# A change to a kernel

A Trainium2 kernel in raw Bass. Each change is traced through the code before it is run; then its result is given, and at the end why.

## The inputs

From the reference program:

~~~python
D_MODEL = 1024
BATCH = 1
SEQ = 1024
DEPTH = 1
CHUNK = 64
Q_BLOCK = 128
PLE_DIM = 256
DEEPNORM_ALPHA = (2 * DEPTH) ** 0.25
DEEPNORM_BETA = (8 * DEPTH) ** -0.25
LN_EPS = 1e-5
RMS_EPS = 1e-6
MIX_WIDTH = D_MODEL
HEAD_DIM = 64
POOL_WIDTH = MIX_WIDTH // 4
POOL_GROUPS = 4
POOL_GROUP_DIM = POOL_WIDTH // POOL_GROUPS
POOL_WINDOWS = (2, 4, 8, 16)
SSD_WIDTH = 3 * MIX_WIDTH // 8
SSD_HEADS = SSD_WIDTH // HEAD_DIM
SSD_GROUPS = 2
SSD_STATE = 128
SSD_CONV = 4
SSD_XBC_WIDTH = SSD_WIDTH + 2 * SSD_GROUPS * SSD_STATE
SB_WIDTH = MIX_WIDTH - POOL_WIDTH - SSD_WIDTH
SB_HEADS = SB_WIDTH // HEAD_DIM
COL_POOL = 0
COL_Z = COL_POOL + POOL_WIDTH
COL_XBC = COL_Z + SSD_WIDTH
COL_DT = COL_XBC + SSD_XBC_WIDTH
COL_Q = COL_DT + SSD_HEADS
COL_K = COL_Q + SB_WIDTH
COL_V = COL_K + SB_WIDTH
IN_COLS = COL_V + SB_WIDTH
D_FF = ((8 * D_MODEL // 3 + 255) // 256) * 256
FFN_CONV = 3
kernel_name = 'hybrid_pool_ssd_stickbreak_deepnorm_trunk'
_drawn_inputs = setup_inputs
def setup_inputs(seed: int = 0) -> dict:
    key = jax.random.key(seed)
    ks = jax.random.split(key, 26)
    def nrm(k, shape, scale):
        return jax.random.normal(k, shape, jnp.float32) * scale
    dt0 = jnp.exp(jax.random.uniform(ks[6], (DEPTH, SSD_HEADS), jnp.float32, np.log(1e-3), np.log(1e-1)))
    return {
        'x': nrm(ks[0], (BATCH, SEQ, D_MODEL), 1.0),
        'p': nrm(ks[1], (DEPTH, BATCH, SEQ, PLE_DIM), 1.0),
        'w_in': nrm(ks[2], (DEPTH, D_MODEL, IN_COLS), D_MODEL ** -0.5),
        'pool_w': nrm(ks[3], (DEPTH, POOL_GROUPS, POOL_GROUP_DIM, POOL_GROUP_DIM), POOL_GROUP_DIM ** -0.5),
        'pool_scale': 1.0 + nrm(ks[4], (DEPTH, POOL_WIDTH), 0.1),
        'ssd_conv_w': nrm(ks[5], (DEPTH, SSD_CONV, SSD_XBC_WIDTH), SSD_CONV ** -0.5),
        'ssd_conv_b': nrm(ks[7], (DEPTH, SSD_XBC_WIDTH), 0.01),
        'ssd_dt_bias': dt0 + jnp.log(-jnp.expm1(-dt0)),
        'ssd_a_log': jnp.log(jax.random.uniform(ks[8], (DEPTH, SSD_HEADS), jnp.float32, 1.0, 16.0)),
        'ssd_d': 1.0 + nrm(ks[9], (DEPTH, SSD_HEADS), 0.1),
        'ssd_norm_w': 1.0 + nrm(ks[10], (DEPTH, SSD_WIDTH), 0.05),
        'w_out': nrm(ks[11], (DEPTH, MIX_WIDTH, D_MODEL), MIX_WIDTH ** -0.5 * DEEPNORM_BETA),
        'ln1_g': 1.0 + nrm(ks[12], (DEPTH, D_MODEL), 0.05),
        'ln1_b': nrm(ks[13], (DEPTH, D_MODEL), 0.01),
        'ffn_w_up': nrm(ks[14], (DEPTH, D_MODEL, 2 * D_FF), D_MODEL ** -0.5),
        'ffn_conv_w': nrm(ks[15], (DEPTH, FFN_CONV, 2 * D_FF), FFN_CONV ** -0.5),
        'ffn_conv_b': nrm(ks[16], (DEPTH, 2 * D_FF), 0.01),
        'ffn_w_down': nrm(ks[17], (DEPTH, D_FF, D_MODEL), D_FF ** -0.5 * DEEPNORM_BETA),
        'ln2_g': 1.0 + nrm(ks[18], (DEPTH, D_MODEL), 0.05),
        'ln2_b': nrm(ks[19], (DEPTH, D_MODEL), 0.01),
        'ple_w_gate': nrm(ks[20], (DEPTH, D_MODEL, D_MODEL), D_MODEL ** -0.5),
        'ple_w_proj': nrm(ks[21], (DEPTH, PLE_DIM, D_MODEL), PLE_DIM ** -0.5 * DEEPNORM_BETA),
    }
def setup_inputs(seed=0):
    import zlib
    import numpy as np
    out = dict(_drawn_inputs(seed))
    spreads = {}
    factors = {'pool_scale': 2.836,
     'ssd_conv_b': 8.0,
     'ssd_d': 2.94,
     'ssd_norm_w': 3.986,
     'ln1_b': 5.434,
     'ffn_conv_b': 8.0,
     'ln2_b': 5.693}
    for name, (base, spread) in spreads.items():
        noise = np.random.default_rng([zlib.crc32(name.encode()), seed]).standard_normal(out[name].shape)
        drawn = base * np.exp(spread * noise) if base else spread * noise
        out[name] = __import__('jax').numpy.asarray(drawn.astype(out[name].dtype))
    for name, factor in factors.items():
        out[name] = (out[name] * factor).astype(out[name].dtype)
    return out
~~~

## The kernel

This version passes the check below. Parts that the changes do not touch are left out, as marked.

~~~python
from contextlib import ExitStack
import numpy as np
import concourse.bass as bass
from concourse import mybir
F32 = mybir.dt.float32
F32R = mybir.dt.float32r
I32 = mybir.dt.int32
SIGN = -2 ** 31
ALU = mybir.AluOpType
ACT = mybir.ActivationFunctionType
P = 128
D = 1024
S = 1024
HALF = 512
KT = D // P
MT = S // P
HEAD = 64
POOL_W = 256
SSD_W = 384
# ... lines 20 to 37 left out
COL_DT = COL_XBC + SSD_W + 4 * STATE
COL_Q = COL_DT + SSD_HEADS
COL_K = COL_Q + 384
COL_V = COL_K + 384
# ... lines 42 to 52 stand in the diff
FFN0 = len(UNITS)
UNITS += [("up", i) for i in range(4)]
UNIT = {u: n for n, u in enumerate(UNITS)}
RAWS = 2
RINGS = 3
RING_OF = {}
for _n, _u in enumerate(UNITS):
    if _u[0] in ("in", "gate", "up"):
        RING_OF[_n] = len(RING_OF)
# ... lines 62 to 67 left out
Z_AT = {PER_PAIR * g + t: MT * g + i for g in range(PAIRS) for i, t in enumerate(Z_TICKS)}
TURN_TICKS = (15, 16)
BANK_TASKS = sorted([(PER_PAIR * g + BLOCK_TICK[k] + 2 * k + 1 - kb, "weights", g, k, kb) for g in range(PAIRS)
                     for k in range(4) for kb in range(2 * k + 2)]
                    + [(PER_PAIR * g + t, "values", g + 1, h, 0) for g in range(PAIRS - 1)
                       for h, t in enumerate(TURN_TICKS)])
BANK_AT = {t[0]: i for i, t in enumerate(BANK_TASKS)}
# ... lines 75 to 80 left out
def z_block(n):
    return n // MT, MT - 1 - n % MT
def weight_column(b):
    return {7: 0, 6: 2048, 5: 3840, 4: 0, 3: 1280, 2: 2304, 1: 3072, 0: 3584}[b]
# ... lines 85 to 95 stand in the diff
    for h in range(2):
        pro.append(("turn", 0, h, p))
        p += 1
    by_step = []
    for g, window in enumerate(WINDOWS):
        pieces = []
        for i, name in enumerate(window):
# ... lines 103 to 109 left out
            if name == "C1":
                for hh in range(2):
                    pieces.append((("turn", PAIRS, hh, p), 0, 1))
                    p += 1
        cost = [1 if it[0] == "sums" else 2 if it[0] == "turn" else 4 if it[1] == "dt" else 6
# ... lines 115 to 128 left out
PROLOGUE, BY_STEP = projection_plan()
# ... lines 130 to 134 left out
for _s, _ps in enumerate(BY_STEP):
    for _it, _part, _parts in _ps:
        if _it[0] == "tile" and _it[2] == 0 and _part == 0:
            STARTS[IN_TILES.index(_it[1])] = _s
SPLIT_AT = {}
for _r in range(5, len(IN_TILES)):
    SPLIT_AT.setdefault(STARTS[_r - 2] + 1, []).append(_r)
def evacuated_at(*names):
    return 1 + max(s for s, d in enumerate(DONE_AT) for it in d if it[:2] in names)
# ... lines 144 to 148 left out
GATE_AT = [t[-1] + 1 for t in TAPS_AT]
for _name in H_TILES[7:10]:
    GATE_AT.append(max(evacuated_at(("tile", _name)) + 1, GATE_AT[-1] + 2))
MEAN_AT = [GATE_AT[5] + 3, GATE_AT[5] + 9]
# ... lines 153 to 158 stand in the diff
FULL = ([(o, 0) for o in OPERANDS] + [(d, 0) for d in (D0A, D1A, D0B, D1B)] + [(A22, 0)]
        + [(o, 1) for o in OPERANDS + (A22,)])
TAIL_OPS = ([(o, 0) for o in OPERANDS + (A22,)] + [(o, 1) for o in OPERANDS + (A22,)]
            + [(D0A, 0), (D1A, 0), (D0B, 1), (D1B, 1), (D0B, 0), (D1B, 0), (D0A, 1), (D1A, 1)])
TAIL_SLOT = {(D0A, 0): 0, (D1A, 0): 1, (D0B, 0): 2, (D1B, 0): 3, (D0A, 1): 4, (D1A, 1): 5}
PRODUCTS = {A11: 1, S1: 2, S2: 3, S3: 4, A12: 5, S4: 6, A22: 7}
LASTC = CHUNKS - 1
# ... lines 166 to 175 left out
BY_RING = {r: n for n, r in RING_OF.items()}
HI_ORDER = [(it[0], it[1], it[2]) for it in PROLOGUE + [i for d in DONE_AT for i in d]
# ... lines 178 to 192 left out
def build(nc, ctx, a, out):
# ... lines 194 to 202 left out
    def sem(name):
        return ctx.enter_context(nc.semaphore(name))
    raw = put("raw", [P, RAWS, D])
# ... lines 206 to 227 left out
    stage = over("x_stage", [P, KT, S], 0)
# ... lines 229 to 276 left out
    on = over("o_norm", [P, 4, D], 15)
    ps = ctx.enter_context(nc.psum_tensor("ps", [P, 8, HALF], F32))
    def two(i):
        return ps[:, 2 * i:2 * i + 2, :].rearrange("p b n -> p (b n)")
    def scores(hd):
        return two(1 + hd)
# ... lines 283 to 285 left out
    def table(name):
        return tab[:, TABLES.index(name), :]
    def param(name, i=0, n=1):
        c = PARAMS[name] + i
# ... lines 290 to 295 stand in the diff
    barrier = sem("barrier")
    p_full = sem("p_full")
    p_free = [sem("p_free%d" % i) for i in range(2)]
    qkv_hi = sem("qkv_hi")
# ... lines 300 to 324 left out
    y_norm, t_full, x1_done, x1_split = sem("y_norm"), sem("t_full"), sem("x1_done"), sem("x1_split")
    u_full, u_free, sig_done = sem("u_full"), sem("u_free"), sem("sig_done")
    t_made, t_hi, t_lo, n1_read = sem("t_made"), sem("t_hi"), sem("t_lo"), sem("n1_read")
# ... lines 328 to 339 left out
    def wait_evacuated(eng, p):
        eng.wait_ge(p_free[p % 2], p // 2 + 1)
    def bank_of(p):
        return ps[:, p if p < 4 else p % 2, :]
    def unit_place(n, lo):
        kind, i = UNITS[n]
        if kind == "x":
            return (xl if lo else xh)[:, i, :]
        if kind == "out":
            return (ol if lo else oh)[i][:, :]
        if kind == "p":
            return (pl if lo else ph)[:, i, :]
        if kind == "proj":
            return (pwl if lo else pwh)[:, i, :]
        return (wl if lo else wh)[:, RING_OF[n] % RINGS, :]
    def wait_ring_free(eng, n):
        if n not in RING_OF or RING_OF[n] < RINGS:
            return
        kind, i = UNITS[BY_RING[RING_OF[n] - RINGS]]
        if kind == "in":
            eng.wait_ge(p_full, PLACE[(IN_TILES[i], 1)] + 1)
        elif kind == "gate":
            eng.wait_ge(u_full, ple_item("gate", i) + 1)
# ... lines 363 to 382 stand in the diff
        s_ = TAIL_SLOT[(o, pp)] if c == LASTC and o not in PRODUCTS else (position(c, o, pp) + 4) % 6
        return (wl if lo else wh)[:, s_ // 2, s_ % 2 * HALF:(s_ % 2 + 1) * HALF]
    def op_raw(c, o, pp):
        if c == LASTC and pp and o not in PRODUCTS:
            return raw[:, raw_a if o in (D0A, D0B) else raw_b, (slice(0, HALF) if o in (D0A, D1A) else slice(HALF, D))]
        return {A11: raw[:, raw_a, 0:HALF], A12: raw[:, raw_a, HALF:D], A22: raw[:, raw_b, HALF:D],
                S1: t0[:, :], S3: t0[:, :], S2: t1, S4: t1,
                D0A: dn_raw[:, 0, :], D0B: dn_raw[:, 0, :], D1A: dn_raw[:, 1, :], D1B: dn_raw[:, 1, :]}[o]
    def wait_op_raw(eng, c, o, pp, it):
        pair = 2 * (c - 1) + pp
        if c == LASTC and pp and o not in PRODUCTS:
            r = raw_a if o in (D0A, D0B) else raw_b
            eng.wait_ge(raw_in[r], 16 * (loads_before[r] + 2 * LASTC + 1))
        elif o in (A11, A12):
            eng.wait_ge(raw_in[raw_a], 16 * (loads_before[raw_a] + pair + 1) + 32 * it)
        elif o == A22:
            eng.wait_ge(raw_in[raw_b], 16 * (loads_before[raw_b] + pair + 1) + 32 * it)
        elif o in (S1, S2, S3, S4):
# ... lines 401 to 403 left out
    def wait_op_place(eng, c, o, pp, it):
# ... lines 405 to 410 left out
        if c == 1 and q < 0:
            eng.wait_ge(u_full, 2 * KT + {0: 3, 1: 3, 2: 4, 3: 4, 4: 2, 5: 2}[q + 6])
# ... lines 413 to 419 left out
    def op_hi(c, o, pp, it=0):
        wait_op_raw(nc.scalar, c, o, pp, it)
        wait_op_place(nc.scalar, c, o, pp, it)
        nc.scalar.activation(op_place(c, o, pp, False), op_raw(c, o, pp), ACT.Copy).then_inc(op_hi_done, 1)
    def op_lo(c, o, pp, it=0):
        nc.vector.wait_ge(op_hi_done, lo_count(c, o, pp) + 18 * it)
        nc.vector.tensor_tensor(op_place(c, o, pp, True), op_raw(c, o, pp), op_place(c, o, pp, False).bitcast(F32),
                                ALU.subtract).then_inc(op_lo_done, 1)
# ... lines 428 to 436 left out
    def _(eng):
        def unit_source(n):
            kind, i = UNITS[n]
# ... lines 440 to 452 stand in the diff
        eng.dma_start(par[:, :], a["params"]).then_inc(const_in, 16)
        eng.dma_start(pool_w[:, :, :].rearrange("p t n -> p (t n)"), a["pool_w"]).then_inc(const_in, 16)
        for n in range(UNIT[("in", 2)], UNIT[("out", OUT_ORDER[-1])] + 1):
            load(n)
        eng.wait_ge(hg_done, 3)
        for m in range(MT):
# ... lines 459 to 461 left out
            if m == 0:
                load(UNIT[("gate", 0)])
                load(UNIT[("gate", 1)])
        for n in range(UNIT[("p", 0)], FFN0 + 4):
            load(n)
        def load_up(c, pp, r, it=0):
            i = 4 * c + 2 * pp + r
            eng.dma_start(raw[:, (raw_b if r else raw_a), :], a["u_up"][i + 4 * it]
                          ).then_inc(raw_in[raw_b if r else raw_a], 16)
        def load_down(c, o, it=0):
# ... lines 472 to 474 left out
        eng.wait_ge(split_done, FFN0 + 3)
        load_up(1, 0, 0)
        eng.wait_ge(split_done, FFN0 + 4)
# ... lines 478 to 497 left out
        for i, (o, r) in enumerate(((S4, raw_a), (A22, raw_b))):
            eng.wait_ge(op_lo_done, lo_count(LASTC, o, 1))
            eng.dma_start(raw[:, r, :], a["u_down"][2 * LASTC + i]).then_inc(raw_in[r], 16)
# ... lines 501 to 518 left out
    def _(eng):
# ... lines 520 to 524 left out
        def piece(it, part, parts):
            kind, name, h, p = it
            bank = bank_of(p)
            if part == 0 and p >= 4:
                wait_evacuated(eng, p - 2 if p >= 6 else p - 4)
            if kind == "tile":
                i = IN_TILES.index(name)
                n = UNIT[("in", i)]
                slot = RING_OF[n] % RINGS
                if part == 0 and h == 0:
                    eng.wait_ge(split_done, n + 1)
                for kt in range(part * KT // parts, (part + 1) * KT // parts):
                    c = slice(kt * P, (kt + 1) * P)
                    s_ = slice(h * HALF, (h + 1) * HALF)
                    if name == "dt":
                        mm(bank, wh[:, slot, c], xh[:, kt, s_], start=kt == 0, stop=False)
                        last = mm(bank, wh[:, slot, c], xl[:, kt, s_], start=False, stop=kt == KT - 1)
                    else:
                        last = three(bank, wh[:, slot, c], wl[:, slot, c], xh[:, kt, s_], xl[:, kt, s_],
                                     kt == 0, kt == KT - 1)
            elif kind == "turn":
                for hh_ in range(2):
                    wait_evacuated(eng, PLACE[(TURNED[name], hh_)])
                src = dtt if TURNED[name] == "dt" else vt[0]
                for j in range(4):
                    last = nc.tensor.transpose(bank[:, j * P:(j + 1) * P], src[:, (4 * h + j) * P:(4 * h + j + 1) * P],
                                               table("ident"))
            else:
                eng.wait_ge(dt_v, 2)
                mm(bank[:, 0:DTN], table("tri_le"), sm[:, 5, :], start=True, stop=True)
                last = mm(bank[:, 64:64 + DTN], table("ones"), sm[:, 5, :], start=True, stop=True)
            if part == parts - 1:
                last.then_inc(p_full, 1)
        def z_scores(n):
# ... lines 559 to 565 left out
            s_, qc = g % 2, slice(b * P, (b + 1) * P)
# ... lines 567 to 594 left out
        def values(i):
# ... lines 596 to 602 left out
                    wait_evacuated(eng, PLACE[("turn0", h)])
            for hd in range(2):
                c = slice(2 * hd * P + (P if first else 0), (2 * hd + 2) * P)
                last = mm(ps[:, 7, c], vn[g % 2][:, kb, :], un[:, c], start=first and hd == 0, stop=True,
# ... lines 607 to 628 stand in the diff
                turn_weights(BANK_AT[t])
            elif t in BANK_AT:
                turn_values(BANK_AT[t])
            for pc in (BY_STEP[t] if t < NTICK else []):
                piece(*pc)
        meet(eng, 1)
        def bank_pair(name):
# ... lines 636 to 638 left out
            elif before:
                eng.wait_ge(d_free[pair], before)
            return two(pair)
        def turn(dst, src):
# ... lines 643 to 646 left out
        def out_rows(m, kts):
# ... lines 648 to 652 left out
            for kt in kts:
                eng.wait_ge(split_done, UNIT[("out", kt)] + 1)
# ... lines 655 to 663 left out
        for name in TASKS:
# ... lines 665 to 721 left out
            elif kind == "po":
                for h in range(2):
                    s_ = slice(h * HALF, (h + 1) * HALF)
                    last = mm(dst[:, s_], pool_w[:, i, :], ht[:, 10 + i, s_], start=True, stop=True)
            elif kind == "rm":
                for j in range(3):
# ... lines 728 to 730 left out
                    for h in range(2):
                        s_ = slice(h * HALF, (h + 1) * HALF)
                        last = mm(dst[:, s_], table("rms_%d" % j), cv[:, 3 + j, s_], start=j == 0, stop=j == 2)
            elif kind == "sp":
                for h in range(2):
                    s_ = slice(h * HALF, (h + 1) * HALF)
                    if i == 0:
                        eng.wait_ge(rms_done, h + 1)
                    last = mm(dst[:, s_], table("from_last" if i else "from_first"), tmp[:, s_],
                              start=True, stop=True)
            last.then_inc(d_full, 1)
        for kt in OUT_ORDER[5:]:
# ... lines 743 to 746 left out
        def back(m):
# ... lines 748 to 750 left out
            dst = two(2 + m % 2)
            for kt in range(KT):
                last = turn(dst[:, kt * P:(kt + 1) * P], yn[:, m % 2, kt * P:(kt + 1) * P])
            last.then_inc(t_full, 1)
        for m in range(2, MT):
            eng.wait_ge(y_read, m - 1)
# ... lines 757 to 775 stand in the diff
            c = slice(j * P, (j + 1) * P)
            for h in range(2):
                s_ = slice(h * HALF, (h + 1) * HALF)
                for i in range(PLE_TILES):
                    last = three(dst[:, s_], pwh[:, i, c], pwl[:, i, c], ph[:, i, s_], pl[:, i, s_],
# ... lines 781 to 793 stand in the diff
            proj_item(j)
        for j in range(2, KT):
            if j == 2:
                eng.wait_ge(u_free, 1)
            else:
                eng.wait_ge(sig_done, j)
            gate_item(j)
            eng.wait_ge(u_free, 2 * j - 1)
            proj_item(j)
        def first_up(t):
            n = FFN0 + t
            dst, slot = up_row(t // 2, t % 2), RING_OF[n] % RINGS
            if t == 1:
                eng.wait_ge(sig_done, KT)
# ... lines 808 to 815 stand in the diff
            bank, t_h, t_l = {
                A11: (x, mh[:, 0:4, first], ml[:, 0:4, first]), S1: (x + 1, t1h, t1l), S2: (y + 1, t2h, t2l),
                S3: (y, mh[:, 0:4, second], ml[:, 0:4, second]), A12: (x, mh[:, 4:8, first], ml[:, 4:8, first]),
# ... lines 819 to 822 left out
            for kt in range(4):
                k = slice(kt * P, (kt + 1) * P)
# ... lines 825 to 829 left out
        def down(c, k, it=0):
            j, h = k // 2, k % 2
            s_, jc = slice(h * HALF, (h + 1) * HALF), slice(j % 4 * P, (j % 4 + 1) * P)
# ... lines 833 to 843 left out
        def last_down(q, jp, k):
            pp, i = divmod(k, 2)
            h_h, h_l = (h2h, h2l) if pp else (hh, hl)
            s_ = slice(q * QUARTER, (q + 1) * QUARTER)
# ... lines 848 to 857 left out
        def even(c, it=0):
# ... lines 859 to 872 left out
        def even_last(c, it=0):
            eng.wait_ge(combined, 10 * (c - 1) + 3 + 10 * it)
            product(c, A22, 0, it)
        def odd(c, it=0):
# ... lines 877 to 894 left out
        def chunk(c, it=0):
# ... lines 896 to 902 left out
        def turn_back(m, halves=(0, 1)):
# ... lines 904 to 949 left out
    def _(eng):
        act = nc.scalar.activation
        def evacuate(it):
            kind, name, h, p = it
            if kind == "sums":
                return
            eng.wait_ge(p_full, p + 1)
            bank = bank_of(p)
            s_ = slice(h * HALF, (h + 1) * HALF)
            if kind == "turn":
                dst = dtt[:, s_] if name == 3 else vn[0][:, 4 * h:4 * h + 4, :].rearrange("p m n -> p (m n)")
                act(dst, bank, ACT.Copy).then_inc(p_free[p % 2], 1)
            elif name in H_TILES:
                if name == "z2":
                    eng.wait_ge(dt_v, 1)
                if name in ("z0", "z1"):
                    eng.wait_ge(pooled, 2)
                if name in ("p0", "p1"):
                    eng.wait_ge(av_done, 2 * TASKS_A_PAIR)
                act(ht[:, H_TILES.index(name), s_], bank, ACT.Copy).then_inc(p_free[p % 2], 1)
            elif name in TURNED:
                g = TURNED.index(name)
                if name == "v2":
                    eng.wait_ge(av_done, TASKS_A_PAIR)
                dst = dtt if name == "dt" else vt[g % 2]
                act(dst[:, s_], bank, ACT.Copy).then_inc(p_free[p % 2], 1)
# ... lines 976 to 982 stand in the diff
        hi(UNIT[("in", 2)])
        for it in PROLOGUE[:4]:
            evacuate(it)
        hi(UNIT[("in", 3)])
        hi(UNIT[("in", 4)])
        for it in PROLOGUE[4:]:
            evacuate(it)
        def sticks(n, hd):
            _, b = z_block(n)
            keys = (b + 1) * P
            z = scores(hd)[:, 0:keys]
            if hd == 0:
# ... lines 995 to 997 left out
        def outputs(g, k):
            eng.wait_ge(av_done, TASKS_A_PAIR * g + sum(2 * j + 2 for j in range(k, 4)))
            q = slice(2 * k * P, (2 * k + 2) * P)
            act(sb[0:HEAD, g, q], ps[0:HEAD, 7, 0:2 * P], ACT.Copy)
            act(sb[HEAD:P, g, q], ps[HEAD:P, 7, 2 * P:4 * P], ACT.Copy).then_inc(o_out, 1)
        for n in range(NTICK + LAG):
            if n in BANK_AT:
                eng.wait_ge(wt_full, BANK_AT[n] + 1)
            if n in BANK_AT and n not in TASK_AT:
                _, _, g, h, _ = BANK_TASKS[BANK_AT[n]]
                act(vn[g % 2][:, 4 * h:4 * h + 4, :].rearrange("p m n -> p (m n)"), ps[:, 6, :],
                    ACT.Copy).then_inc(wt_out, 1)
            if n in TASK_AT:
                _, k, kb = AV_TASKS[TASK_AT[n]]
                c0 = P if kb == 2 * k + 1 else 0
                pair = lambda ap: ap.rearrange("p (h n) -> p h n", h=2)[:, :, c0:]
                act(pair(un[:, :]), pair(ps[:, 6, :]), ACT.Copy).then_inc(wt_out, 1)
            if n - 1 in TASK_AT and AV_TASKS[TASK_AT[n - 1]][2] == 0:
                outputs(*AV_TASKS[TASK_AT[n - 1]][:2])
            if n in Z_AT:
                sticks(Z_AT[n], 0)
                if z_block(Z_AT[n])[1] < 4:
                    sticks(Z_AT[n], 1)
            elif n - 1 in Z_AT and z_block(Z_AT[n - 1])[1] >= 4:
                sticks(Z_AT[n - 1], 1)
            for it in (DONE_AT[n - 1] if 1 <= n <= NTICK else []):
                evacuate(it)
# ... lines 1025 to 1034 left out
            if n in MEAN_AT:
                i = MEAN_AT.index(n)
                eng.wait_ge(pool_sum, i + 1)
                for src, rows in ((pa, slice(0, HEAD)), (pb, slice(HEAD, P))):
# ... lines 1039 to 1067 left out
        for g in range(2):
            src, free = task("bt%d" % g)
            act(bn[:, g, :, :].rearrange("p m n -> p (m n)"), src, ACT.Copy).then_inc(free, 1)
# ... lines 1071 to 1083 left out
        for g in range(PAIRS):
            act(mh[:, 5 + g, :], sb[:, g, :], ACT.Copy).then_inc(mixh, 1)
        for g in range(2):
            src, free = task("cb%d" % g)
            act(cb[:, g, :], src, ACT.Copy).then_inc(free, 1)
# ... lines 1089 to 1094 left out
        for k in range(2):
            src, free = task("po%d" % k)
            act(mh[:, k, :], src, ACT.Copy, scale=param("pool_scale", k)).then_inc(mixh, 1)
# ... lines 1098 to 1105 left out
        for k, unit in enumerate(OUT_ORDER[5:]):
# ... lines 1107 to 1109 left out
            act(mh[:, 2 + i, :], cv[:, i, :], ACT.Copy).then_inc(mixh, 1)
# ... lines 1111 to 1131 left out
        for j in range(KT):
            item = ple_item("gate", j)
            eng.wait_ge(u_full, item + 1)
            if j >= 2:
                eng.wait_ge(u_free, 2 * j - 2)
            act(sig[:, j % 2, :], two(item % 2), ACT.Sigmoid).then_inc(sig_done, 1)
            if j < 4:
                eng.wait_ge(t_made, 4 * j + 1)
                act(t1h[:, j, :], t0[:, :], ACT.Copy).then_inc(t_hi, 1)
# ... lines 1141 to 1143 left out
        def tap(c, pp, r, it=0):
            t = 2 * pp + r
            if c == 0:
                eng.wait_ge(u_full, 2 * KT + t + 1)
# ... lines 1148 to 1154 left out
        def silu(c, pp, it=0):
            eng.wait_ge(row_done, 4 * c + 2 * pp + 1 + 4 * it)
            act(cf[:, 0, :], cf[:, 0, :], ACT.Silu).then_inc(silu_ff, 1)
        def h_high(c, pp, it=0):
# ... lines 1159 to 1163 left out
            act((h2h if c == LASTC else hh)[pp][:, :], cf[:, 0, :], ACT.Copy).then_inc(hh_done, 1)
        def p1_copy(c, pp, it=0):
# ... lines 1166 to 1170 left out
            act(pu[:, 0, :], ps[:, X_BANK[pp], :], ACT.Copy).then_inc(p1_done, 1)
        eng.wait_ge(u_full, 2 * KT)
        act(t2h[:, :, :], sum_t[0][:, :, :], ACT.Copy).then_inc(t_hi, 4)
        for i in range(2):
            act(t4h[:, 2 * i:2 * i + 2, :], sum_4[i][:, :, :], ACT.Copy).then_inc(t_hi, 2)
# ... lines 1176 to 1185 left out
        eng.wait_ge(n1_read, 1)
        act(mh[:, 0:4, HALF:S], sum_t[1][:, :, :], ACT.Copy).then_inc(t_hi, 4)
# ... lines 1188 to 1196 left out
        def chunk(c, it=0):
# ... lines 1198 to 1268 left out
    def _(eng):
        v = nc.vector
        chained = [0]
        def link(ins):
            chained[0] += 1
            ins.then_inc(dve_chain, 1)
            eng.wait_ge(dve_chain, chained[0])
        def evacuate(it):
            kind, name, h, p = it
            if kind == "sums":
                eng.wait_ge(p_full, p + 1)
                v.tensor_copy(sm[:, 6:8, :], ps[:, p % 2, 0:128].rearrange("p (k n) -> p k n", k=2)[:, :, 0:DTN]
                              ).then_inc(p_free[p % 2], 1)
                wait_evacuated(eng, p)
                v.tensor_tensor(sm[:, 8, :], sm[:, 7, :], sm[:, 6, :], ALU.subtract).then_inc(decay_done, 1)
            elif kind == "turn" and name == 3:
                wait_evacuated(eng, p)
                f = slice(4 * h * SSD_HEADS, 4 * (h + 1) * SSD_HEADS)
                by_tile = lambda ap: ap.rearrange("p (m n) -> p m n", m=4)
                src = by_tile(dtt[:, h * HALF:(h + 1) * HALF])
                link(v.tensor_tensor(by_tile(sm[:, 0, f]), src[:, :, 0:SSD_HEADS],
                                     by_tile(param("dt_bias", 4 * h * SSD_HEADS, 4 * SSD_HEADS)), ALU.add))
                link(v.tensor_tensor(by_tile(sm[:, 0, f]), by_tile(sm[:, 0, f]), src[:, :, HEAD:HEAD + SSD_HEADS],
                                     ALU.add))
            elif kind == "tile" and name[0] in "qk":
                g, s_ = int(name[1]), slice(h * HALF, (h + 1) * HALF)
                eng.wait_ge(qkv_hi, HI_ORDER.index((kind, name, h)) + 1)
                hi_, lo_ = (qh, ql) if name[0] == "q" else (kh, kl)
                v.tensor_tensor(lo_[g % 2][:, s_], bank_of(p), hi_[g % 2][:, s_].bitcast(F32),
                                ALU.subtract).then_inc(p_free[p % 2], 1)
        def split_dt(n):
            eng.wait_ge(hi_done, n + 1)
            second = lambda ap: ap.rearrange("p (k c) -> p k c", k=KT)[:, :, HEAD:HEAD + SSD_HEADS]
            h_, l_ = unit_place(n, False), unit_place(n, True)
# ... lines 1303 to 1309 stand in the diff
        for it in PROLOGUE[:4]:
            evacuate(it)
        lo(UNIT[("in", 3)])
        lo(UNIT[("in", 4)])
        for it in PROLOGUE[4:]:
            evacuate(it)
# ... lines 1316 to 1324 left out
        for n in range(NTICK + LAG):
# ... lines 1326 to 1345 left out
            for j, at in enumerate(TAPS_AT):
                if n in at:
# ... lines 1348 to 1350 left out
                    ins = v.scalar_tensor_tensor(out=cv[:, j, b:], in0=ht[:, j, :S - b],
# ... lines 1352 to 1355 left out
                    else:
                        ins.then_inc(conv_done, 1)
# ... lines 1358 to 1375 left out
        for k in range(4):
            src, free = task("xt%d" % k)
            for c in range(2):
                ch = 2 * k + c
                ins = v.tensor_tensor(heads(xdt[:, ch, :]), heads(src[:, c * HALF:c * HALF + SSD_W]),
                                      per_head(3, ch), ALU.mult)
                (ins.then_inc(free, 1) if c else ins.then_inc(xdt_done, 1))
        def argument(h):
# ... lines 1384 to 1386 left out
            for c in range(MT):
                t = slice(c * P, (c + 1) * P)
                ins = v.scalar_tensor_tensor(out=tmp[:, t], in0=src[:, t],
                                             scalar=sm[:, 6, c * SSD_HEADS + h:c * SSD_HEADS + h + 1],
                                             in1=table("cap_le"), op0=ALU.subtract, op1=ALU.min)
            ins.then_inc(arg_done, 1)
# ... lines 1393 to 1406 left out
        for k in range(4):
            src, free = task("st%d" % k)
            for c in range(2 if k < 3 else 1):
# ... lines 1410 to 1413 left out
                ins = v.tensor_tensor(hs[:, ch + 1, :], hs[:, ch + 1, :], src[:, c * HALF:c * HALF + SSD_W], ALU.add)
                if c or k == 3:
                    ins.then_inc(free, 1)
# ... lines 1417 to 1433 left out
        for k in range(2):
            src, free = task("po%d" % k)
            eng.wait_ge(mixh, 4 + k)
            v.scalar_tensor_tensor(out=ml[:, k, :], in0=src, scalar=param("pool_scale", k),
                                   in1=mh[:, k, :].bitcast(F32), op0=ALU.mult, op1=ALU.subtract).then_inc(free, 1)
        gated(2)
        eng.wait_ge(split_done, UNIT[("out", 7)])
# ... lines 1441 to 1446 left out
        def mix_lo(k):
            i = (1, 0, 2)[k]
            eng.wait_ge(mixh, 6 + k)
            v.tensor_tensor(ml[:, 2 + i, :], cv[:, i, :], mh[:, 2 + i, :].bitcast(F32),
                            ALU.subtract).then_inc(ssd_split, 1)
# ... lines 1452 to 1456 left out
        for h in range(2):
            s_ = slice(h * HALF, (h + 1) * HALF)
            v.reciprocal(tmp[:, s_], tmp[:, s_]).then_inc(rms_done, 1)
# ... lines 1460 to 1475 left out
        def split_x1(m):
# ... lines 1477 to 1479 left out
            v.tensor_tensor(ml[:, :, t], acc[:, :, t], mh[:, :, t].bitcast(F32), ALU.subtract).then_inc(x1_split, 1)
# ... lines 1481 to 1505 left out
        for j in range(KT):
            item = ple_item("proj", j)
            eng.wait_ge(sig_done, j + 1)
            if j < 4:
                eng.wait_ge(t_hi, j + 1)
                v.tensor_tensor(t1l[:, j, :], t0[:, :], t1h[:, j, :].bitcast(F32), ALU.subtract).then_inc(t_lo, 1)
            eng.wait_ge(u_full, item + 1)
            v.tensor_tensor(sig[:, j % 2, :], sig[:, j % 2, :], two(item % 2), ALU.mult).then_inc(u_free, 1)
# ... lines 1514 to 1520 left out
        def taps(c, pp, r, it=0, parts=(1, 2)):
# ... lines 1522 to 1532 left out
        def glu(c, pp, it=0):
# ... lines 1534 to 1536 left out
        def h_low(c, pp, it=0):
            eng.wait_ge(hh_done, 2 * c + pp + 1 + 2 * it)
            h_h, h_l = (h2h, h2l) if c == LASTC else (hh, hl)
            v.tensor_tensor(h_l[pp][:, :], cf[:, 0, :], h_h[pp][:, :].bitcast(F32), ALU.subtract).then_inc(h_done, 1)
        def combine(c, pp, step, it=0):
# ... lines 1542 to 1546 left out
            if step == 1:
                eng.wait_ge(p1_done, 2 * (c - 1) + pp + 1 + 2 * it)
                ins = v.tensor_tensor(u2, p1, ps[:, y + 1, :], ALU.add)
            elif step == 2:
                eng.wait_ge(combined, n + 1 + 10 * it)
                ins = v.tensor_tensor(p1, u2, ps[:, x + 1, :], ALU.add)
            elif step == 3:
                eng.wait_ge(combined, n + 2 + 10 * it)
                ins = v.tensor_tensor(ps[:, y + 1, :], p1, ps[:, y, :], ALU.add)
            elif step == 4:
                ins = v.tensor_tensor(ps[:, x + 1, :], u2, ps[:, x + 1, :], ALU.add)
            else:
                ins = v.tensor_tensor(ps[:, y, :], u2, ps[:, y, :], ALU.add)
            ins.then_inc(combined, 1)
        def add_down(c, ks, it=0):
# ... lines 1562 to 1581 left out
        v.tensor_tensor(t2l[:, :, :], sum_t[0][:, :, :], t2h[:, :, :].bitcast(F32), ALU.subtract).then_inc(t_lo, 4)
        for i in range(2):
            eng.wait_ge(t_hi, 10 + 2 * i)
            v.tensor_tensor(t4l[:, 2 * i:2 * i + 2, :], sum_4[i][:, :, :], t4h[:, 2 * i:2 * i + 2, :].bitcast(F32),
                            ALU.subtract).then_inc(t_lo, 2)
# ... lines 1587 to 1595 left out
        v.tensor_tensor(ml[:, 0:4, HALF:S], sum_t[1][:, :, :], mh[:, 0:4, HALF:S].bitcast(F32),
                        ALU.subtract).then_inc(t_lo, 4)
# ... lines 1598 to 1606 left out
        def chunk(c, it=0):
# ... lines 1608 to 1697 left out
        def final_statistics(m, halves=(0, 1)):
            for h in halves:
                eng.wait_ge(o_full, 2 * m + h + 1 if m < MT - 2 else 2 * (MT - 2) + (1, 3, 2, 4)[2 * (m - MT + 2) + h])
                ins = v.bn_stats(st[:, m, 6 * h:6 * h + 6], rows(m)[:, h * HALF:(h + 1) * HALF])
# ... lines 1702 to 1737 left out
    def _(eng):
        g = nc.gpsimd
        chained = [0]
        def link(ins):
            chained[0] += 1
            ins.then_inc(pool_chain, 1)
            eng.wait_ge(pool_chain, chained[0])
        def doubled(dst, src, k, rows, done=None):
            link(g.tensor_copy(dst[rows, :k], src[rows, :k]))
            ins = g.tensor_tensor(dst[rows, k:], src[rows, k:], src[rows, :S - k], ALU.add)
            if done is None:
                link(ins)
            else:
                ins.then_inc(done, 1)
        every, upper = slice(0, P), slice(HEAD, P)
        def mean_and_rest(i):
            eng.wait_ge(pool_scaled, i + 1)
            link(g.tensor_tensor(pb[:, 0:16], pb[:, 0:16], table("pool_cnt")[:, 16 * i:16 * i + 16], ALU.mult))
            g.tensor_tensor(ht[:, 10 + i, :], pb[:, :], ht[:, 10 + i, :], ALU.subtract).then_inc(pooled, 1)
            eng.wait_ge(pooled, i + 1)
        def gate(j):
# ... lines 1759 to 1789 left out
        pair, before = task_place("st3")
        eng.wait_ge(d_free[pair], before + 1)
        for k in range(PAIRS):
            eng.wait_ge(mixh, k + 1)
            g.tensor_tensor(ml[:, 5 + k, :], sb[:, k, :], mh[:, 5 + k, :].bitcast(F32),
                            ALU.subtract).then_inc(sb_split, 1)
# ... lines 1796 to 1799 left out
        for j in range(4):
            if j:
                eng.wait_ge(t_lo, j)
            g.tensor_tensor(t0[:, :], acc[:, j, hi_half], acc[:, j, lo_half], ALU.subtract).then_inc(t_made, 1)
            eng.wait_ge(t_made, 4 * j + 1)
            g.tensor_tensor(sum_t[0][:, j, :], acc[:, 4 + j, hi_half], t0[:, :], ALU.subtract).then_inc(t_made, 1)
            g.tensor_tensor(sum_t[1][:, j, :], acc[:, 4 + j, hi_half], acc[:, j, hi_half],
                            ALU.subtract).then_inc(t_made, 1)
            eng.wait_ge(t_made, 4 * j + 3)
            g.tensor_tensor(sum_4[j // 2][:, j % 2, :], acc[:, 4 + j, lo_half], sum_t[0][:, j, :],
                            ALU.subtract).then_inc(t_made, 1)
        def weight_sums(c, pp, it=0):
# ... lines 1812 to 1821 left out
            g.tensor_tensor(t1, t0[:, :], wa[:, 0:HALF], ALU.subtract).then_inc(sum_done, 1)
            eng.wait_ge(op_lo_done, lo_count(c, S1, pp) + 18 * it)
            eng.wait_ge(sum_done, n + 2 + 8 * it)
            g.tensor_tensor(t0[:, :], wa[:, 0:HALF], wb[:, 0:HALF], ALU.subtract).then_inc(sum_done, 1)
            eng.wait_ge(op_lo_done, lo_count(c, S2, pp) + 18 * it)
            g.tensor_tensor(t1, wa[:, HALF:D], t1, ALU.subtract).then_inc(sum_done, 1)
# ... lines 1828 to 1908 left out
~~~

## The check

Each version is built for the chip and then run in the instruction-level simulator with its race detector on. The run must end, and the outputs must be finite and agree with the reference within bounds. A version can fail by a data race, a semaphore race, a deadlock, NaN or inf, wrong values, a read of memory that it has not written, or a refusal by the build. The simulator fills memory that was never written with NaN and refuses most reads of bytes that still belong to an earlier tile.

## Change 1, to the kernel above

~~~diff
--- before.py
+++ after.py
@@ -42,11 +42,12 @@
 H_TILES = ["x0", "x1", "x2", "B0", "B1", "C0", "C1", "z0", "z1", "z2", "p0", "p1"]
 WINDOWS = [["v1", "q1", "k1", "x0", "x1", "x2"], ["v2", "q2", "k2", "B0", "B1", "C0"],
            ["p0", "p1", "dt", "C1", "z0", "z1", "z2"]]
-IN_TILES = ["v0", "q0", "k0"] + [t for w in WINDOWS for t in w]
+IN_TILES = ["q0", "k0", "v0"] + [t for w in WINDOWS for t in w]
 IN_COLS = {"q": COL_Q, "k": COL_K, "v": COL_V, "x": COL_XBC, "B": COL_XBC + SSD_W,
            "C": COL_XBC + SSD_W + 2 * STATE, "z": COL_Z, "p": 0}
 TURNED = ["v0", "v1", "v2", "dt"]
-UNITS = [("in", 0), ("in", 1)] + [("x", i) for i in range(KT)] + [("in", i) for i in range(2, len(IN_TILES))]
+UNITS = [("in", 0), ("x", 0), ("in", 1)] + [("x", i) for i in range(1, KT)]
+UNITS += [("in", i) for i in range(2, len(IN_TILES))]
 OUT_ORDER = [5, 6, 7, 0, 1, 3, 2, 4]
 UNITS += [("out", i) for i in OUT_ORDER] + [("gate", 0), ("gate", 1)] + [("p", i) for i in range(PLE_TILES)]
 UNITS += [("proj", i) for i in range(PLE_TILES)] + [("gate", i) for i in range(2, KT)]
@@ -85,11 +86,13 @@
 def ple_item(kind, j):
     return (2 * j if j > 1 else j) + (0 if kind == "gate" else 1 if j > 1 else 2)
 def raw_place(n):
-    return n if n < UNIT[("x", 0)] else n - KT
+    return sum(1 for u in UNITS[:n] if u[0] != "x")
+def raw_before(n):
+    return max(i for i in range(n) if UNITS[i][0] != "x" and raw_place(i) == raw_place(n) - RAWS)
 def projection_plan():
     p = 0
     pro = []
-    for name in ("v0", "q0", "k0"):
+    for name in IN_TILES[:3]:
         for h in range(2):
             pro.append(("tile", name, h, p))
             p += 1
@@ -153,6 +156,7 @@
 DT_AT = evacuated_at(("turn", 3)) + 1
 SUMS_AT = 2 + next(s for s, d in enumerate(DONE_AT) if any(it[0] == "sums" for it in d))
 QUARTER = 2 * P
+HALVES = (slice(0, HALF), slice(HALF, S))
 A11, S1, S2, S3, A12, S4, A22 = "a11", "s1", "s2", "s3", "a12", "s4", "a22"
 OPERANDS = (A11, S1, S2, S3, A12, S4)
 D0A, D1A, D0B, D1B = "d0a", "d1a", "d0b", "d1b"
@@ -290,6 +294,8 @@
         return par[:, c:c + n]
     const_in = sem("const_in")
     x_raw = [sem("x_raw%d" % i) for i in range(KT)]
+    first_in = [sem("first_in%d" % i) for i in range(2)]
+    first_hi, first_lo = sem("first_hi"), sem("first_lo")
     raw_in = [sem("raw_in%d" % i) for i in range(RAWS)]
     hi_done = sem("hi_done")
     split_done = sem("split_done")
@@ -363,20 +369,22 @@
         else:
             eng.wait_ge(u_full, 2 * KT + i + 1)
     def unit_raw(n):
-        return stage[:, UNITS[n][1], :] if UNITS[n][0] == "x" else raw[:, n % RAWS, :]
+        return stage[:, UNITS[n][1], :] if UNITS[n][0] == "x" else raw[:, raw_place(n) % RAWS, :]
     def hi(n):
         if UNITS[n][0] == "x":
             nc.scalar.wait_ge(x_raw[UNITS[n][1]], 16)
         else:
-            nc.scalar.wait_ge(raw_in[n % RAWS], 16 * (raw_place(n) // RAWS + 1))
+            nc.scalar.wait_ge(raw_in[raw_place(n) % RAWS], 16 * (raw_place(n) // RAWS + 1))
         wait_ring_free(nc.scalar, n)
         nc.scalar.activation(unit_place(n, False), unit_raw(n), ACT.Copy).then_inc(hi_done, 1)
     def lo(n, eng=nc.vector):
         eng.wait_ge(hi_done, n + 1)
         eng.tensor_tensor(unit_place(n, True), unit_raw(n), unit_place(n, False).bitcast(F32),
                                 ALU.subtract).then_inc(split_done, 1)
+    FIRST = ((0, HALVES[0]), (1, HALVES[0]), (1, HALVES[1]), (0, HALVES[1]))
     raw_a, raw_b = (FFN0 + 4) % RAWS, (FFN0 + 5) % RAWS
-    loads_before = [sum(1 for n, u in enumerate(UNITS) if u[0] != "x" and n % RAWS == r) for r in range(RAWS)]
+    loads_before = [sum(1 for n, u in enumerate(UNITS) if u[0] != "x" and raw_place(n) % RAWS == r)
+                    for r in range(RAWS)]
     def op_place(c, o, pp, lo):
         if c == LASTC and pp and o in (D0B, D1B):
             return (last_l if lo else last_h)[:, (D0B, D1B).index(o), :]
@@ -440,13 +448,17 @@
             return a["u_" + kind][i]
         def load(n):
             if raw_place(n) >= RAWS:
-                eng.wait_ge(split_done, n - RAWS + 1 if raw_place(n) >= 2 * RAWS else n - KT - RAWS + 1)
-            eng.dma_start(raw[:, n % RAWS, :], unit_source(n)).then_inc(raw_in[n % RAWS], 16)
+                eng.wait_ge(split_done, raw_before(n) + 1)
+            r = raw_place(n) % RAWS
+            eng.dma_start(raw[:, r, :], unit_source(n)).then_inc(raw_in[r], 16)
         def load_x(i):
             eng.dma_start(stage[:, i, :], unit_source(UNIT[("x", i)])).then_inc(x_raw[i], 16)
-        load(0)
-        load_x(0)
-        load(1)
+        h0, h1 = HALVES
+        eng.dma_start(raw[:, 0, h0], unit_source(0)[:, h0]).then_inc(first_in[0], 16)
+        eng.dma_start(stage[:, 0, h0], unit_source(1)[:, h0]).then_inc(first_in[1], 16)
+        eng.dma_start(stage[:, 0, h1], unit_source(1)[:, h1]).then_inc(x_raw[0], 16)
+        eng.dma_start(raw[:, 0, h1], unit_source(0)[:, h1]).then_inc(raw_in[0], 16)
+        load(UNIT[("in", 1)])
         for i in range(1, KT):
             load_x(i)
         eng.dma_start(tab[:, :, :].rearrange("p t n -> p (t n)"), a["tables"]).then_inc(const_in, 16)
@@ -607,22 +619,29 @@
                           skip_group_check=True)
             last.then_inc(av_done, 1)
         for kt in range(KT):
-            eng.wait_ge(split_done, UNIT[("x", kt)] + 1)
+            if kt:
+                eng.wait_ge(split_done, UNIT[("x", kt)] + 1)
             c = slice(kt * P, (kt + 1) * P)
             for kind, name, h, p in PROLOGUE[:4]:
                 s_ = slice(h * HALF, (h + 1) * HALF)
                 i = IN_TILES.index(name)
+                if kt == 0 and i == 0:
+                    eng.wait_ge(first_lo, 2 + h)
+                elif kt == 0 and h == 0:
+                    eng.wait_ge(split_done, UNIT[("in", 1)] + 1)
                 last = three(bank_of(p), wh[:, i, c], wl[:, i, c], xh[:, kt, s_], xl[:, kt, s_],
                              kt == 0, kt == KT - 1)
                 if kt == KT - 1:
                     last.then_inc(p_full, 1)
-        for it in PROLOGUE[4:]:
-            if it[0] == "turn":
-                eng.wait_ge(const_in, 48)
+        for it in PROLOGUE[4:6]:
             piece(it, 0, 1)
+        eng.wait_ge(const_in, 48)
         for t in range(NTICK + LAG):
             if t in Z_AT:
                 z_scores(Z_AT[t])
+            if t == 0:
+                for it in PROLOGUE[6:]:
+                    piece(it, 0, 1)
             if t - 1 in TASK_AT:
                 values(BANK_AT[t - 1])
             if t in TASK_AT:
@@ -757,19 +776,18 @@
             out_rows(m, OUT_ORDER).then_inc(y_full, 1)
             back(m - 2)
         back(MT - 2)
-        def column_tile(dst, slot, n, halves):
+        def column_tile(dst, slot, n, spans):
             eng.wait_ge(split_done, n + 1)
-            for h in halves:
-                s_ = slice(h * HALF, (h + 1) * HALF)
+            for s_ in spans:
                 for kt in range(KT):
                     c = slice(kt * P, (kt + 1) * P)
                     last = three(dst[:, s_], wh[:, slot, c], wl[:, slot, c], mh[:, kt, s_], ml[:, kt, s_],
                                  kt == 0, kt == KT - 1)
             return last
-        def gate_item(j, halves=(0, 1)):
+        def gate_item(j, spans=HALVES):
             n = UNIT[("gate", j)]
-            last = column_tile(two(ple_item("gate", j) % 2), RING_OF[n] % RINGS, n, halves)
-            if 1 in halves:
+            last = column_tile(two(ple_item("gate", j) % 2), RING_OF[n] % RINGS, n, spans)
+            if spans[-1].stop == S:
                 last.then_inc(u_full, 1)
         def proj_item(j):
             dst = two(ple_item("proj", j) % 2)
@@ -781,13 +799,14 @@
                                  i == 0, i == PLE_TILES - 1)
             last.then_inc(u_full, 1)
         eng.wait_ge(x1_split, MT // 2)
-        gate_item(0, (0,))
+        gate_item(0, HALVES[:1])
         back(MT - 1)
         eng.wait_ge(y_read, MT)
-        gate_item(1, (0,))
-        eng.wait_ge(x1_split, MT)
-        gate_item(0, (1,))
-        gate_item(1, (1,))
+        gate_item(1, HALVES[:1])
+        for q in (2, 3):
+            eng.wait_ge(x1_split, 2 * q + 2)
+            for j in range(2):
+                gate_item(j, (slice(q * QUARTER, (q + 1) * QUARTER),))
         eng.wait_ge(split_done, UNIT[("proj", 1)] + 1)
         for j in range(2):
             eng.wait_ge(sig_done, j + 1)
@@ -808,8 +827,8 @@
             elif t == 2:
                 eng.wait_ge(u_free, 2 * KT)
             elif t == 3:
-                column_tile(dst, slot, n, (1,)).then_inc(n1_read, 1)
-            column_tile(dst, slot, n, (0,) if t == 3 else (0, 1)).then_inc(u_full, 1)
+                column_tile(dst, slot, n, HALVES[1:]).then_inc(n1_read, 1)
+            column_tile(dst, slot, n, HALVES[:1] if t == 3 else HALVES).then_inc(u_full, 1)
         def product(c, o, pp, it=0):
             first, second = slice(0, HALF), slice(HALF, S)
             x, y = X_BANK[pp], Y_BANK[pp]
@@ -976,7 +995,14 @@
             else:
                 g = int(name[1])
                 act((qh if name[0] == "q" else kh)[g % 2][:, s_], bank, ACT.Copy).then_inc(qkv_hi, 1)
-        for n in range(UNIT[("in", 2)]):
+        for i, (n, s_) in enumerate(FIRST):
+            eng.wait_ge((first_in[0], first_in[1], x_raw[0], raw_in[0])[i], 16)
+            ins = act(unit_place(n, False)[:, s_], unit_raw(n)[:, s_], ACT.Copy)
+            if i < 3:
+                ins.then_inc(first_hi, 1)
+            else:
+                ins.then_inc(hi_done, 2)
+        for n in range(2, UNIT[("in", 2)]):
             hi(n)
         eng.wait_ge(const_in, 48)
         nc.scalar.preload_act_table(ACT.Sigmoid)
@@ -1303,7 +1329,18 @@
             link(v.tensor_tensor(l_, unit_raw(n), h_.bitcast(F32), ALU.subtract))
             v.tensor_copy(second(h_), second(l_).bitcast(F32)).then_inc(split_done, 1)
         link(v.memset(zero[:, :], 0.0))
-        for n in range(UNIT[("in", 2)] + 1):
+        for i, (n, s_) in enumerate(FIRST):
+            if i < 3:
+                eng.wait_ge(first_hi, i + 1)
+            else:
+                eng.wait_ge(hi_done, 2)
+            ins = v.tensor_tensor(unit_place(n, True)[:, s_], unit_raw(n)[:, s_], unit_place(n, False)[:, s_].bitcast(F32),
+                                  ALU.subtract)
+            if i < 3:
+                ins.then_inc(first_lo, 1)
+            else:
+                ins.then_inc(split_done, 2)
+        for n in range(2, UNIT[("in", 2)] + 1):
             lo(n)
         eng.wait_ge(const_in, 48)
         link(v.tensor_scalar(cap_gt[:, :], table("cap_le"), -1.0, NEG / SCALE, ALU.mult, ALU.max))
~~~

### Trace

1. The hunks in order.
 - `IN_TILES` starts q0, k0, v0. `UNITS` becomes in0, x0, in1, x1..x7, in2 and so on.
 - `raw_place` counts non-x units, `raw_before` is new, and `projection_plan` follows `IN_TILES[:3]`.
 - `HALVES` and the semaphores `first_in`, `first_hi`, `first_lo` are new.
 - `unit_raw`, `hi`, `load` and `loads_before` index raw by `raw_place`.
 - Units 0 and 1 are loaded, copied and split by halves.
 - The PE prologue takes its first waits on `first_lo`. The turns of v0 move behind the first `z_scores`.
 - Gates 0 and 1 compute their second half in quarters in banks 0 to 3.
 - `first_up` passes slices.

2. Does the numbering stay whole? Units: 0 in0, 1 x0, 2 in1, 3..9 x1..x7, 10 in2. Raw places are 0 for unit 0, 1 for unit 2, 2 for unit 10, 3 for unit 11. From unit 10 on, `raw_place(n) = n - 8` has the parity of n, so `raw_a` and `raw_b` keep their slots. `load(10)` waits `split_done` 1 (unit 0), `load(11)` waits 3 (unit 2), `load(12)` waits 11 (unit 10). Each is the previous holder of the slot. `hi(10)` waits `raw_in[0]` 32: 16 from the second half of unit 0 and 16 from `load(10)`. The counts agree.

3. Are the half loads covered? ACT waits `first_in[0]`, `first_in[1]`, `x_raw[0]`, `raw_in[0]`, each at 16, in the order of `FIRST`. Every DMA has its own semaphore at that time, and the later `raw_in[0]` increment needs `split_done` first. The DVE waits `first_hi` 1, 2, 3, then `hi_done` 2. The final copy adds 2, so `hi(2)` makes 3 and `lo(2)` waits 3. All bytes of units 0 and 1 are written.

4. PE, kt=0: q0 h0 needs the weight's first half and x0's first half, which is `first_lo` 2. h1 needs 3. k0 waits `split_done` 3. At kt=1 the wait is `split_done` 4, which covers the weight's second half, first read at kt=4. These waits cover every read.

5. Gate quarters: `x1_split` 6 covers row tiles 4 and 5, and 8 covers 6 and 7. The groups [512:768] and [768:1024] share a bank, but each finishes before the next starts. The Trainium skill, on PSUM, says that a first matmul clears bits over the bank and leaves data, so the finished quarter survives. `spans[-1].stop == S` holds only for the last quarter, so `u_full` rises once per gate, gate 0 first. ACT reads banks 0 and 1 while PE goes on in 2 and 3. Nothing is amiss here.

6. Prologue places: q0 p=0,1; k0 p=2,3; v0 p=4,5; turns p=6,7. `bank_of` gives banks 0,1,2,3,0,1,0,1. `piece` at p=4 waits `wait_evacuated(eng, p - 4)`, that is `p_free[0]` >= 1; p=6 waits for p=4, `p_free[0]` >= 3. The bank reuse itself is guarded.

7. Who increments `p_free`? For q and k tiles the DVE does, after the low split (`...ALU.subtract).then_inc(p_free[p % 2], 1)`). For v tiles ACT does (`act(dst[:, s_], bank, ACT.Copy).then_inc(p_free[p % 2], 1)`). Before the change `p_free[0]` received ACT (v0, p=0), DVE (q0, p=2), DVE (k0, p=4). The DVE's p=2 waited on `qkv_hi`, which followed ACT's p=0, so the three were in a fixed order. After the change it receives DVE (q0, p=0), DVE (k0, p=2), ACT (v0, p=4).

8. Does anything order ACT's p=4 increment after the DVE's p=2 increment?
 - ACT's `evacuate` of v0 waits only `p_full` 5.
 - PE's p=4 tile waits `p_free[0]` 1 (the DVE's p=0) and `split_done` 11 (in2, which the DVE splits before its evacuations).
 - In between ACT does `hi(11)` and `hi(12)`, whose waits are on `raw_in` and on `p_full` 2 and 4.
 - The loads behind them wait `split_done` 3 and 11.

 None of these contains the low split of k0. So `p_free[0]` can stand at 2 from p=0 and p=4 with k0's low half still being written. `p_free[1]` is the same with p=1, 3, 5. Later tiles are safe, since p>=6 waits for p-2.

9. Which wait asks for the value 2? The first `z_scores` (block 7 of head pair 0) reads all of k0 and q0's second half, and its scores go to banks 2 and 3, the banks of p=2 and 3. It therefore has to wait for p=2 and 3. With `wait_evacuated` that is `p_free[p % 2]` >= 2. The waits of `z_scores` stand in lines left out; the only printed helper for this is `wait_evacuated`, and `values` uses that idiom. Before the change k0 was p=4,5 and the value was 3. Now the turns, whose waits are `p_free` >= 3, come after this call at t=0, so nothing earlier on PE covers the gap if block 7 is at tick 0.

10. Is a deadlock possible from the moved turns? ACT evacuates p=4..7 before `sticks`. PE issues `z_scores` before the turns, with no scores outstanding, so it needs nothing from ACT's later work. v0's evacuations precede the turns. No cycle shows in the printed lines.

11. The remaining order: ring slot 2 now holds v0, and the unit that follows in it waits `p_full` 6, v0's place 5 plus 1. `const_in` 48 stands before the first table read on PE. The weight packing on the host is left out, and printed names derive from `IN_TILES`.

12. Weighing: numbering, half loads and gate quarters hold. The open place is `p_free`, which ACT and the DVE now increment without order while a wait for 2 must tell k0's evacuation from v0's. That is most likely reported as a semaphore race at the first scores. The residual doubt is the unseen form of the wait in `z_scores`.

Verdict before the run: it fails with a semaphore race (chance of passing: 39 in 100).

### Result

The version failed with a semaphore race.

~~~text
SemaphoreRace: PE (I-561) waits for semaphore $119 p_free0 >= 2, which can be met by DVE (I-7039) (incremented it to 2) and also by Activation (I-5707) (incremented it to 3): on hardware the wait may pass after either.
~~~

## Trying a fix

Steps 7 to 9 found it: PE's `p_free0 >= 2` needs the DVE's increment for k0 (p=2), yet Activation's for v0 (p=4) is not ordered behind it. Activation must wait for p - 2 before releasing v0; PE's bank waits can stay. `p_free[1]` has the same gap.

~~~diff
--- before.py
+++ after.py
@@ -991,4 +991,6 @@
                 if name == "v2":
                     eng.wait_ge(av_done, TASKS_A_PAIR)
+                if name == "v0":
+                    wait_evacuated(eng, p - 2)
                 dst = dtt if name == "dt" else vt[g % 2]
                 act(dst[:, s_], bank, ACT.Copy).then_inc(p_free[p % 2], 1)
~~~

Activation's increments for p=4 and p=5 now follow the DVE's for p=2 and p=3, so an uncounted increment comes after all that a wait for 2 counts. The DVE reaches those evacuations after Activation's own copies of q0 and k0, already issued, so no cycle arises. No count changes. The remaining risk is a second fault in left-out lines, such as another wait written for the old tile order. Chance of passing: 85 in 100.

The patched version passed the check.

The pass bears out the new order for both semaphores: Activation's release of v0 now follows the DVE's release of k0. The patch cures the fault. It gives up the freedom of Activation's v0 copies to run before k0's low split is done. The printed `p - 4` in PE's `piece` is another place, where `p - 2` would hold back v0's matmuls instead. The patched version was not run on a chip.

## Why change 1 failed

The deciding rule: for a wait for at least a count, an increment that it does not count is safe when it is ordered after the wait, or after the increments that it counted. v0's increment was ordered after neither.

In the kernel before change 1 ACT's increment (v0, place 0) came first, since DVE's place 2 waited for `qkv_hi`, which ACT raised afterwards. DVE then made the next two in its own order.

On hardware PE could read k0's low half unfinished or overwrite a bank DVE still reads. The Trainium skill's "PSUM — Partial Sum Buffer" page calls it a collision when two engines access one bank and quadrant at the same time. Timing may hide this on a chip; not run.

The trace in hindsight. The forecast was right, and by the real cause. Step 8 decided it, with the list of waits that leave k0's low split out. Step 9 rested on left-out lines for the form of the wait in `z_scores`; the message settles the semaphore and the value, though it does not name the function. Step 12's doubt closes with it. Two bank lists are loose, and neither changes the forecast: by `two`, the second halves of gates 0 and 1 in step 1 lie in banks 1 and 3, and by `scores`, banks 2 and 3 in step 9 are those of `hd` 0, while `hd` 1 has banks 4 and 5. Step 10's claim of no cycle is not settled by the failing run, but the patched version keeps the moved turns and its run ended, which bears the claim out there.

To carry over. When a reordering changes which engine makes each increment of a shared counting semaphore, list the increments by engine and value, and for each wait check that every increment it does not count is ordered after the wait or after the increments that it counts.
